# A change to a kernel

A Trainium2 kernel in Tile. Each change is traced through the code before it is run; then its result is given, and at the end why.

## The inputs

From the reference program:

~~~python
D_MODEL = 1024
BATCH = 1
SEQ = 1024
DEPTH = 2
DEC_BATCH = 1
DEC_SEQ = 32
PAST_LEN = 512
CHUNK = 64
N_A_LAYERS = DEPTH // 2
N_B_LAYERS = DEPTH - N_A_LAYERS
NH_A = 4
DK_A = 128
DV_A = 256
QK_A = NH_A * DK_A
V_A = NH_A * DV_A
CONV_W = 4
MLSTM_CHUNK = CHUNK
IN_A = 2 * QK_A + 2 * V_A + 2 * NH_A
NH_B = 16
NKV_B = 4
HD_B = 64
GQ_B = NH_B // NKV_B
KV_W = NKV_B * HD_B
N_PREV_CHUNKS = 8
BAND = N_PREV_CHUNKS * CHUNK
MAX_REL = 128
N_REL = 2 * MAX_REL + 1
D_FF = 4 * D_MODEL
ALPHA = (2 * DEPTH) ** 0.25
BETA = (8 * DEPTH) ** -0.25
LN_EPS = 1e-5
HEAD_NORM_EPS = 1e-6
kernel_name = 'yoco_mlstm_chunkband_stream_step'
~~~

The reference program's inputs, by name, type and shape:

~~~text
x_prompt: float32 [1, 1024, 1024]
x_sample: float32 [1, 32, 1024]
c_prompt: float32 [1, 1024]
c_sample: float32 [1, 1024]
state_conv: float32 [1, 1, 3, 1024]
state_C: float32 [1, 1, 4, 256, 128]
state_n: float32 [1, 1, 4, 128]
state_m: float32 [1, 1, 4]
cache_k: float32 [1, 512, 4, 64]
cache_v: float32 [1, 512, 4, 64]
w_ada: float32 [2, 1024, 6144]
b_ada: float32 [2, 6144]
ln_g: float32 [2, 2, 1024]
ln_b: float32 [2, 2, 1024]
w_in_a: float32 [1, 1024, 3080]
b_if_a: float32 [1, 8]
conv_w_a: float32 [1, 4, 1024]
conv_b_a: float32 [1, 1024]
mhn_g_a: float32 [1, 4, 256]
w_out_a: float32 [1, 1024, 1024]
w_ada_kv: float32 [1024, 2048]
b_ada_kv: float32 [2048]
w_kv: float32 [1024, 512]
w_q_b: float32 [1, 1024, 1024]
rel_bias_b: float32 [1, 16, 257]
w_out_b: float32 [1, 1024, 1024]
w_up: float32 [2, 1024, 4096]
w_down: float32 [2, 4096, 1024]
~~~

## The kernel

This version passes the check below. Parts that the changes do not touch are left out, as marked.

~~~python
from contextlib import ExitStack
import concourse.bass as bass
import concourse.tile as tile
from concourse import mybir
from concourse.masks import make_identity
from concourse._compat import with_exitstack
F32 = mybir.dt.float32
F32R = mybir.dt.float32r
AF = mybir.ActivationFunctionType
ALU = mybir.AluOpType
PSUM = bass.MemoryType.PSUM
DRAM = bass.MemoryType.DRAM
P = 128
D = 1024
KC = D // P
TP = 1024
# ... lines 17 to 28 left out
def segs(t0, n):
    out = []
    if t0 < TP:
        m = min(t0 + n, TP) - t0
        out.append((0, m, 0))
        if m < n:
            out.append((m, n - m, 1))
    else:
        out.append((0, n, 1))
    return out
class Flow:
    def __init__(self):
        self.tasks = []
    def add(self, gen, wait=0.0, now=False, carry=False):
        self.tasks.append([gen, next(gen) if now else wait, carry])
        return gen
    def tick(self, us=1.0):
        for t in list(self.tasks):
            t[1] -= us
            if t[1] <= 0:
                wait = next(t[0], self)
                if wait is self:
# ... lines 51 to 53 left out
    def finish(self, gen=None):
        for t in list(self.tasks):
            if gen is None or t[0] is gen:
                for _ in t[0]:
                    pass
                self.tasks.remove(t)
@with_exitstack
def trunk_kernel(ctx: ExitStack, tc: tile.TileContext, a, o):
# ... lines 62 to 64 left out
    dr = ctx.enter_context(tc.tile_pool(name="dram", bufs=1, space=DRAM))
    ring = ctx.enter_context(tc.tile_pool(name="ring", bufs=1, reuse_waits="tile"))
    def raw_tile(shape, name):
        return ring.tile(shape, F32, tag="raw", name=name, bufs=3)
# ... lines 69 to 71 left out
    def wtile(name, srcs, ncols=256, pool=None, eng=None, between=None):
        raw = raw_tile([P, 4, ncols], f"raw_{name}")
        for dst, src in srcs(raw):
            nc.sync.dma_start(dst, src)
        if pool is None:
            w = ring.tile([P, 2, 4, ncols], F32R, tag="wc", name=f"w_{name}", bufs=6)
# ... lines 78 to 86 left out
    def proj(ps, n, halves, j, mov):
        nk = 4 * len(halves)
        for k in range(nk):
# ... lines 90 to 94 left out
            nc.tensor.matmul(ps, wl, mov(0, k), start=False, stop=(k == nk - 1))
# ... lines 96 to 139 left out
    def nmt(name):
        return pa.tile([P, 512], F32, tag="nm", name=name, bufs=2)
    bank_n = [0]
    def bank(name):
        bank_n[0] += 1
        return (tpt, nmt, adat, mmt, tpt, nmt, mmt, mmt)[bank_n[0] % 8](name)
    def wc_tile(shape, name):
        return ring.tile(shape, F32, tag="wc", name=name, bufs=6)
# ... lines 148 to 251 left out
    def ada_fix(base, parts):
        for i, kind in parts:
# ... lines 254 to 259 left out
        for cnd in range(2):
# ... lines 261 to 284 left out
    def bias_table(tmp_f):
# ... lines 286 to 295 left out
        for h0 in range(0, 16, 4):
            yield 1.0
            nc.sync.dma_start(bias_d[h0:h0 + 4], bass.AP(e_d.tensor, e_d.offset + 640 * h0 + 63,
# ... lines 299 to 305 left out
        off = hl * UF + k * T + t0
        return U[:, off:off + n]
    def modulate(src, n, scale, shift, dst_h, dst_l, tmp, eng=None):
        nc.scalar.activation(dst_h, src, AF.Identity, bias=shift, scale=scale)
        if eng is None or eng is nc.gpsimd:
# ... lines 311 to 370 left out
    def neglogsig(dst, src):
        nc.scalar.activation(dst, src, AF.Abs)
        nc.scalar.activation(dst, dst, AF.Exp, scale=-1.0)
        nc.scalar.activation(dst, dst, AF.Ln, bias=1.0)
        nc.vector.scalar_tensor_tensor(dst, src, 0.0, dst, op0=ALU.min, op1=ALU.subtract)
# ... lines 376 to 383 left out
    def v_weight(h, half):
        def srcs(raw):
# ... lines 386 to 388 left out
            if h == 0:
                r.append((raw[:, :, 256:264], w_in[r0:r0 + 512, 3072:3080].rearrange("(k p) c -> p k c", p=P)))
# ... lines 391 to 408 left out
    def v_proj(h, after):
        ws = [v_weight(h, half) for half in range(2)]
        vts = []
        for t in range(NT):
# ... lines 413 to 415 left out
            vts.append(v_out(ps, h, t))
# ... lines 417 to 484 left out
    def qk_proj(h, after):
# ... lines 486 to 491 left out
        for j in range(2):
# ... lines 493 to 520 left out
            out.append(y)
# ... lines 522 to 537 left out
    def mlstm(h, qT, kT, vts):
# ... lines 539 to 545 left out
        live = {}
        def geo(c):
            return (CH, c * CH, c * CH) if c < NCK else (TS, TP + 3, TP)
        def scores(c):
            L, yo, to = geo(c)
            if c == NCK:
                cl = raw_tile([P, 2, P], f"cl_{h}")
                nc.sync.dma_start(cl, a["state_C"][0, 0, h].rearrange("(j p) k -> p j k", p=P))
                ps = tpt(f"clp_{h}")
                for j in range(2):
                    nc.tensor.transpose(ps[:, j * P:(j + 1) * P], cl[:, j], ident)
                c0 = A.tile([P, 258], F32, tag="ct", name=f"ct0_{h}", bufs=3)
                nc.vector.tensor_copy(c0[:, :256], ps[:, :256])
                nc.gpsimd.tensor_copy(c0[:, 256:257], n0c[:, h:h + 1])
                live["c0"] = c0
            W = A.tile([P, P], F32, tag="W", name=f"W_{h}_{c}", bufs=3)
            nc.scalar.activation(W[:L, :L], rc[:L, 0, to:to + L], AF.Exp, bias=ae[:L, c, h:h + 1])
            pst = tpt(f"S_{h}_{c}")
            nc.tensor.matmul(pst[:L, :L], kT[:, yo:yo + L], qT[:, yo:yo + L], start=True, stop=True)
            nc.tensor.transpose(pst[:L, 256:256 + P], kT[:, yo:yo + L], ident)
            sT = A.tile([P, P], F32, tag="sT", name=f"sT_{h}_{c}", bufs=2)
            nc.vector.tensor_mul(sT[:L, :L], pst[:L, :L], W[:L, :L])
            qc = None
            if c > 0:
                qc = A.tile([P, P], F32, tag="qc", name=f"qc_{h}_{c}", bufs=2)
                nc.gpsimd.tensor_mul(qc[:, :L], qT[:, yo:yo + L], rc[:, 1, to:to + L])
            kw = A.tile([P, P], F32, tag="kw", name=f"kw_{h}_{c}", bufs=2)
            nc.scalar.activation(kw[:L], pst[:L, 256:256 + P], AF.Copy, scale=W[:L, L - 1:L])
            live[c] = (sT, qc, kw)
        def values(c):
            L, yo, to = geo(c)
            sT, qc, kw = live[c]
            vt = vts[c]
            prev = live["c0"] if c == NCK else ct.get(c - 1)
            num = nmt(f"num_{h}_{c}")
            nc.tensor.matmul(num[:L, :257], sT[:L, :L], vt[:L, :257], start=True, stop=qc is None)
            if qc is not None:
                nc.tensor.matmul(num[:L, :257], qc[:, :L], prev[:, :257], start=False, stop=True)
            cu = nmt(f"cu_{h}_{c}")
            nc.tensor.matmul(cu[:, :257], kw[:L, :], vt[:L, :257], start=True, stop=True)
            cn = ct[c] = A.tile([P, 258], F32, tag="ct", name=f"ct_{h}_{c}", bufs=3)
            if prev is not None:
                nc.vector.scalar_tensor_tensor(cn[:, :257], prev[:, :257], albc[:, h, c:c + 1], cu[:, :257],
                                               op0=ALU.mult, op1=ALU.add)
            else:
                nc.vector.tensor_copy(cn[:, :257], cu[:, :257])
            slot = c % 3
            if slot == 0:
                live["sm"] = A.tile([P, 3, 8], F32, tag="sm", name=f"sm_{h}_{c}", bufs=2)
                if c + 3 > NCK:
                    nc.gpsimd.memset(live["sm"], 1.0)
            sm = live["sm"]
            st = A.tile([P, 6], F32, tag="st", name=f"st_{h}_{c}", bufs=3)
            nc.vector.bn_stats(st[:L], num[:L, :256])
            nc.vector.bn_aggr(sm[:L, slot, 0:2], st[:L])
            hn = live[c] = A.tile([P, 256], F32, tag="hn", name=f"hn_{h}_{c}", bufs=4)
            nc.scalar.copy(hn[:L], num[:L, :256])
            nc.scalar.copy(sm[:L, slot, 2:3], num[:L, 256:257])
            if slot == 2:
                scales(c - 2, sm)
# ... lines 606 to 642 left out
        for i in range(NT + 3):
            if i < NT:
                scores(i)
            if 1 <= i <= NT:
                values(i - 1)
# ... lines 648 to 667 left out
    for _ in xT[0]:
        pass
    for k in range(6, 8):
        ada_mm(k)
    vw.append(v_weight(0, 1))
# ... lines 673 to 675 left out
    for _ in uT[0]:
        pass
    flow.add(small_params(), SP)
    def next_u(bi, k):
        if bi < 2:
            if bi or k > 1:
                next(xT[bi + 1])
                next(uT[bi + 1])
            if k == KC - 1:
                for g in (xT[bi + 1], uT[bi + 1]):
                    for _ in g:
                        pass
# ... lines 688 to 694 left out
        room = ring.tile([P, 2112], F32, tag="wc", name="ada_room", bufs=6)
# ... lines 696 to 708 left out
    for h in range(1, NH):
# ... lines 710 to 716 left out
        qk.append(qk_proj(h, after_qk))
        vts.append(v_proj(h, tick))
# ... lines 719 to 737 left out
    units = [0]
# ... lines 739 to 743 left out
    def after_o():
        flow.tick()
        units[0] += 1
        if units[0] % 4 == 0:
            flow.add(split_heads(*TBS[units[0] // 4 - 1]))
# ... lines 749 to 755 left out
    class Halves:
        def __init__(self, tiles, t0=0, n=T):
# ... lines 758 to 760 left out
        def __getitem__(self, at):
            if at[1] == slice(None):
                return self.part(at[2].start, at[2].stop - at[2].start)
            k, t = at[1], at[2] if len(at) > 2 else slice(0, self.n)
            k0 = k.start if isinstance(k, slice) else k
            i = k0 // 4
            k = slice(k0 - 4 * i, k.stop - 4 * i) if isinstance(k, slice) else k - 4 * i
# ... lines 768 to 784 left out
    def make_layer(acc, pp, uo, cut=None):
        def mm(name):
            return pp(name)
        def modulate_cut(x, t0, n, gb, k, nm):
            tmp = tmp_t([P, 384], f"ut_{nm}")
            tiles = []
            off = 0
            while off < n:
                w = min(n - off, cut - (t0 + off) % cut)
                tiles.append((off, w))
# ... lines 795 to 805 left out
        def norm(ti, ni, nm, w, affine=True, after=None):
            t0, n = TBS[ti]
            x = acc[ti]
            def t2(name):
                return tmp_t([P, 2, n], f"{name}_{nm}")
            def halves(s, name):
                sr = tmp_t([P, 2, n], f"{name}r_{nm}", F32R)
                split(sr[:, 0], sr[:, 1], s[:, 0])
                return sr
            def total(sr, name):
                ps = mm(f"{name}_{nm}")
# ... lines 817 to 848 left out
            for i in range(0, KC, 2):
                nc.vector.tensor_mul(x[:, i:i + 2], x[:, i:i + 2], w2[:, 0:1].broadcast_to([P, 2, n]))
                for k in (i, i + 1):
                    if cut:
                        modulate_cut(x[:, k], t0, n, comb[:, ni, k], k, f"{nm}_{k}")
                        continue
                    for off, m, cnd in segs(t0, n):
                        tmp = tmp_t([P, 384], f"ut_{nm}_{k}_{off}")
# ... lines 857 to 871 left out
        def pieces(t0, n):
# ... lines 873 to 875 left out
            for ti, (b0, bn) in enumerate(TBS):
                lo, hi = max(t0, b0), min(t0 + n, b0 + bn)
                if hi > lo:
                    out.append((lo - t0, hi - lo, acc[ti][:, :, lo - b0:hi - b0]))
# ... lines 880 to 921 left out
        def add_gated(ti, ps, gate, fc):
            for off, m, cnd in segs(*TBS[ti]):
                x = acc[ti][:, fc, off:off + m]
                nc.vector.scalar_tensor_tensor(x, ps[:, off:off + m], gate[:, fc, cnd:cnd + 1], x,
                                               op0=ALU.mult, op1=ALU.add)
        def add_gated_at(t0, n, ps, gate, fc):
            for off, m, x in pieces(t0, n):
                for o, mm_, cnd in segs(t0 + off, m):
                    xs = x[:, fc, o:o + mm_]
                    nc.vector.scalar_tensor_tensor(xs, ps[:, off + o:off + o + mm_], gate[:, fc, cnd:cnd + 1], xs,
                                                   op0=ALU.mult, op1=ALU.add)
        def out_proj(groups, order, wsrc, mov, gate, after_tb, nm, width=None, after_pr=None):
            for gi, grp in enumerate(groups):
                ws = {pr: [wsrc(pr, half) for half in range(2)] for pr in grp}
                for ti in order:
                    n = TBS[ti][1]
                    nn = n if width is None else width[ti]
                    for pr in grp:
                        for j in range(2):
                            ps = mm(f"op_{nm}_{2 * pr + j}_{ti}")
# ... lines 942 to 946 left out
                    if gi == len(groups) - 1:
                        after_tb(ti)
        return mm, norm, norm_out, out_proj, gain_shift, add_gated_at
    QN = T // 4
# ... lines 951 to 974 left out
    def mlp7(L):
# ... lines 976 to 978 left out
        hd = [[dr.tile([7, P, kg, 2, QN], F32, name=f"hd{l}_{g}_{tp}") for tp in range(2)]
# ... lines 980 to 997 left out
        def h_place(pb, tp):
            g = [i for i, (p0, kg) in enumerate(GRP) if p0 <= pb][-1]
            return hd[g][tp][:, :, pb - GRP[g][0]].rearrange("f p l t -> p f (l t)")
        def h_forms(pb, tp, H):
# ... lines 1002 to 1009 left out
            dst = h_place(pb, tp)
            nc.vector.tensor_sub(H[:, 4:6], H[:, 0:3:2], bass.AP(H.tensor, H[:, 1].offset, [H.ap[0], [-QN, 2], [1, QN]]))
            split(hl[:, :, 0], hl[:, :, 1], H[:, 1:5])
            nc.sync.dma_start(dst[:, 0:4], hl.bitcast(F32).rearrange("p f l t -> p f (l t)"))
# ... lines 1014 to 1017 left out
            nc.sync.dma_start(dst[:, 4:7], hm.bitcast(F32).rearrange("p f l t -> p f (l t)"))
# ... lines 1019 to 1069 left out
        def forms(src, kg, nm):
            raw = []
            for i in range(2):
                r = raw_tile([P, kg, 256], f"rdn_{nm}_{i}")
                nc.sync.dma_start(r, src(i))
                raw.append(r)
            out = []
            def pair():
                w = ring.tile([P, 2, 2, kg, P], F32R, tag="wc", name=f"wf_{nm}_{len(out)}", bufs=6)
# ... lines 1079 to 1087 left out
            s1, s2, s3, s4 = (tmp_t([P, kg, P], f"s{i}_{nm}") for i in range(4))
# ... lines 1089 to 1133 left out
        units = [(g, m, [(tp0,), (tp1,)] if g + m == 0 else [(tp0, tp1)]) for g in range(len(grps)) for m in range(4)]
        def dn_forms(i):
            g, m, _ = units[i]
            p0, kg = GRP[g]
            return forms(lambda s_: w_dn[p0 * 256:(p0 + kg) * 256, m * 256:(m + 1) * 256].rearrange(
                "(k s p) c -> s p k c", s=2, p=P)[s_], kg, f"d{l}_{i}")
        seq = L.seq
        jobs = [(n, tp) for n, (pb, tps) in enumerate(seq) for tp in tps]
        makers = [lambda pb=pb: up_forms(pb) for pb, _ in seq] + [lambda i=i: dn_forms(i) for i in range(len(units))]
        preps, got = {}, {}
        def prep(n):
            if n < len(makers):
                preps[n] = makers[n]()
                next(preps[n])
        def advance(n, i):
            if n + 1 in preps and i in (0, 1, 3, 5):
                got[n + 1] = next(preps[n + 1])
# ... lines 1151 to 1160 left out
        def h_load(g, c, hl=None):
            src = hpl[4 * order_p[g] + c]
            if hl is not None:
# ... lines 1164 to 1169 left out
        def dn_plain(g, fc, t0, n):
            ps = mm(f"dn{l}_{g}_{fc}_{t0}")
            proj(ps[:, :n], n, [w_plain(g, fc // 2)], fc % 2, lambda hl, k: hs_p[g, k](hl, t0, n))
            L.add(t0, n, ps, L.gate, fc)
# ... lines 1174 to 1185 left out
        next(tf)
        next(tf)
        rest = L.first[3:]
        for j, pb in enumerate(rest):
            for f in range(2):
# ... lines 1191 to 1197 left out
                    exts[tp1] = ring.tile([P, 2, KG, QN], F32R, tag="wc", name=f"exu_{l}", bufs=6)
# ... lines 1199 to 1202 left out
                for n in {2: (1,), 3: (1,), 4: (1,), 5: (1,), 6: (1,), 7: (1,), 8: (0,), 9: (0,), 11: (0, 2),
                          12: (2,), 13: (2, 0)}.get(at, ()):
                    if n < 2:
                        next(tfs[n], None)
                    else:
                        got[0] = next(preps[0])
# ... lines 1209 to 1214 left out
        def fill(g, into, most=99):
            kg = GRP[g][1]
            while want and len(rooms.free) >= kg and most:
                most -= 1
                if g >= len(GRP) - 3:
                    late = g == len(GRP) - 1 or g == len(GRP) - 2 and len(into) < 10
                    rooms.free.sort(key=lambda r: any(r[0] is t for t in f4s[:3]) == late)
                tp, f = want.pop(0)
                into[tp, f] = rooms.load(hd[g][tp][f], kg)
        def unit(g, m, phases, ws, step, after):
            kg = GRP[g][1]
            for tps in phases:
                ps = {}
                for i, (w, f, b, c, q) in enumerate(PRODS):
# ... lines 1229 to 1241 left out
                    if tps is phases[-1]:
                        step(i)
        prep(1)
        got[0] = next(preps[0])
# ... lines 1246 to 1280 left out
        if not NW:
            assert not first_h
            L.down()
            for g in range(8):
                if g < 7:
                    for pr in range(4):
# ... lines 1287 to 1294 left out
                        for fc in (2 * pr, 2 * pr + 1):
                            for t0, n in TBS if g else blocks_p:
                                dn_plain(g, fc, t0, n)
                else:
                    for pr in range(4):
                        w_plain(g, pr)
                    for t0, n in L.blocks:
                        for fc in range(KC):
                            dn_plain(g, fc, t0, n)
# ... lines 1304 to 1311 left out
        with tc.manual_schedule(engines={mybir.EngineType.PE}):
            for i, (g, m, phases) in enumerate(units):
# ... lines 1314 to 1317 left out
                    rooms.add(ring.tile([P, KG, 2, QN], F32R, tag="wc", name=f"fx_w{l}", bufs=6))
# ... lines 1319 to 1340 left out
        for t0, n in L.blocks:
            for fc in range(KC):
                ps = mm(f"dn{l}_{fc}_{t0}")
                proj(ps[:, :n], n, [ws[fc // 2]], fc % 2, lambda hl, k: hs[k][:, hl, t0:t0 + n])
                L.add(t0, n, ps, L.gate, fc)
# ... lines 1346 to 1359 left out
    mm, norm, _, out_proj, _, add_gated_at = make_layer(acc, bank, uap)
# ... lines 1361 to 1379 left out
    h_cm.__exit__(None, None, None)
    def ada_some():
        yield from ada_cols(a["w_ada_kv"], 0, 96, 8, mm, tmp_t, ADA_B)
    def ada_rest():
        yield from ada_wide(a["w_ada"][1], 0, 48, 24, mm, tmp_t, wc_tile, ADA_W)
        yield from bias_table(tmp_t)
        yield from ada_wide(a["w_ada"][1], 3 * D, 72, 24, mm, tmp_t, wc_tile, ADA_W)
        yield from ada_wide(a["w_ada_kv"], D, 104, 8, mm, tmp_t, wc_tile, ADA_W)
        ada_fix(48, [(1, "sc"), (2, "g"), (4, "sc"), (5, "g")])
        ada_fix(96, [(1, "sc")])
        combine(1, lng(1), lnb(1), ada_part(1, 1), ada_part(1, 0))
        combine(2, lng(2), lnb(2), ada_part(1, 4), ada_part(1, 3))
    class L0:
        wups = wup0
        l, nw, pace, alloc, add, gate = 0, 0, 480, mm, add_gated_at, ada_part(0, 5)
        blocks = TBS
        pairs, quarters = (0, 1), (0, 1, 2, 3)
        first = FIRST
        seq = [(pb, (1,) if pb in FIRST else (0, 1)) for pb in SEQ]
        def u(hl, k, q):
            return uap(hl, k, q * QN, QN)
        def ready(i):
            flow.finish(norms[fwd[i]])
        def rows(k, n, hl):
            return U[:, hl * UF + k * T:hl * UF + (k + n) * T].rearrange("p (k t) -> p k t", t=T)
        def u4(hl, tp, kap, q):
            t0 = (2 * tp + q) * QN
            return L0.rows(4 * kap, 4, hl)[:, :, t0:t0 + QN]
        def strips(i):
            tp = L0.pairs[0]
            return L0.rows(2 * i % KC, 2, 2 * i // KC)[:, :, 2 * tp * QN:2 * (tp + 1) * QN]
        def half(c):
            return L0.rows(2 * c, 2, 0)
        def scratch(i):
            t = accp0.tile([P, 2, 2, KG, QN], F32R, tag=f"acc{i}", name=f"TF0_{i}")
            return [[t[:, n, hl] for hl in range(2)] for n in range(2)]
        def reload(m):
            i = m // 2
            if m % 2 == 0:
                acc["all"].tiles[i] = acc_half0(i, "ACX")
            k = m % 2 * 2
            nc.sync.dma_start(acc["all"].tiles[i][:, k:k + 2], xsp[3][:, 4 * i + k:4 * i + k + 2])
        def seven():
            norms["ada"] = flow.add(ada_some())
        def down():
            flow.finish(norms["ada"])
            norms["ada"] = flow.add(ada_rest(), carry=True)
        def after(blk):
            t0, n = blk
            ti = TBS.index(blk)
            flow.finish(norms["ada"])
            norms[ti] = flow.add(norm(ti, 1, f"n01_{ti}", W01[ti], False, lambda ti: acc_dma(
                xsp[1][:, :, t0:t0 + n], acc[ti], True)), now=NOW)
    mlp7(L0)
    qo_cm, QOT = [], []
    def qo(c):
        return QOT[c // 6][:, :, :, c % 6, :]
    wq = a["w_q_b"][0]
    for gi, grp in enumerate(((0, 1, 2), (3,))):
        ws = {pr: [wblock(f"q{pr}_{half}", wq, 512 * half, 256 * pr) for half in range(2)] for pr in grp}
        for ti, (t0, n) in enumerate(TBS):
            if gi == 0:
                flow.finish(norms[ti])
                if ti == 1:
                    flow.finish(norms[2])
                    acc_cm0.__exit__(None, None, None)
                qo_cm.append(tc.tile_pool(name=f"qo{ti}", bufs=1, reuse_waits="tile"))
                QOT.append(qo_cm[ti].__enter__().tile([P, 2, 2, 6 if ti < 2 else 5, 256], F32R, name=f"QO{ti}"))
                if ti == 2:
                    nc.vector.memset(qo(16)[:, :, :, 128:256].bitcast(F32), 0.0)
            for fc in [f for pr in grp for f in (2 * pr, 2 * pr + 1)]:
                g, r = fc // 2, 2 * (fc % 2)
                gp, e = g // 2, g % 2
                ps = mm(f"q_{fc}_{t0}")
                proj(ps[:, :n], n, ws[fc // 2], fc % 2, lambda hl, k: uap(hl, k, t0, n))
                for hd in range(2):
                    for off, m, cnd in segs(t0, n):
                        if cnd == 0:
                            dst = QOT[ti][:, e, gp, 0:m // 64, (r + hd) * 64:(r + hd + 1) * 64]
                            src = ps[64 * hd:64 * hd + 64, off:off + m].rearrange("p (c i) -> p c i", i=64)
# ... lines 1460 to 1466 stand in the diff
    up_cm.__exit__(None, None, None)
    NKEY = TP + 512 + TS
    kv_cm = tc.tile_pool(name="kv", bufs=1, side="right", reuse_waits="tile")
    kvp = kv_cm.__enter__()
    kk = [kvp.tile([P, 4, NKEY], F32R, name=f"k{i}") for i in range(2)]
    V = kvp.tile([P, 13, 256], F32, name="V")
    wkv = [[wblock(f"kv{pr}_{half}", a["w_kv"], 512 * half, 256 * pr) for half in range(2)] for pr in range(2)]
    KCOPY = [(nc.scalar.copy, nc.scalar.copy), (nc.vector.tensor_copy, nc.vector.tensor_copy)]
    def put_keys(src, m, pos, nm, wait=0.0):
        kd = [tmp_t([P, 256], f"kd{i}_{nm}", F32R) for i in range(2)]
        nc.scalar.copy(kd[0][:m], src)
        nc.vector.tensor_sub(kd[1][:m], src, kd[0][:m].bitcast(F32))
        yield wait
        ps = bank(f"kt_{nm}").rearrange("p (i b t) -> p i b t", i=2, b=2)
        for i in range(2):
            for b in range(2):
                nc.tensor.transpose(ps[:, i, b, :m], kd[i][:m, b * P:(b + 1) * P].bitcast(F32), ident[:m, :m])
        for i in range(2):
            for g0 in range(2):
                for half in range(2):
                    dst = kk[i][64 * half:64 * half + 64, g0::2, pos:pos + m]
                    KCOPY[i][half != g0](dst, ps[64 * g0:64 * g0 + 64, i, :, :m])
    ck, cv = a["cache_k"][0].rearrange("s g d -> s (g d)"), a["cache_v"][0].rearrange("s g d -> s (g d)")
    kvss = cp.tile([P, 2, KC, 2], F32, name="kvss")
    kvsc, kvsh = kvss[:, 0], kvss[:, 1]
    for cnd in range(2):
        nc.vector.tensor_mul(kvsc[:, :, cnd], lng(1), ada[:, 104:112, cnd])
        nc.vector.tensor_mul(kvsh[:, :, cnd], lnb(1), ada[:, 104:112, cnd])
        nc.vector.tensor_add(kvsh[:, :, cnd], kvsh[:, :, cnd], ada[:, 96:104, cnd])
    def kv_input(t):
        m = P if t < NT - 1 else TS
        cnd = 0 if t < NT - 1 else 1
        xr = raw_tile([P, KC, P], f"x1_{t}")
        nc.sync.dma_start(xr[:, :, :m], xsp[1][:, :, t * P:t * P + m])
        uk = ring.tile([P, 2, KC, P], F32R, tag="wc", name=f"uk_{t}", bufs=6)
        if m < P:
            nc.vector.memset(uk.bitcast(F32), 0.0)
        x = xr[:, :, :m]
        nc.gpsimd.tensor_mul(x, x, kvsc[:, :, cnd:cnd + 1].broadcast_to([P, KC, m]))
        nc.vector.tensor_add(x, x, kvsh[:, :, cnd:cnd + 1].broadcast_to([P, KC, m]))
        split(uk[:, 0, :, :m], uk[:, 1, :, :m], x)
        return uk
    uks = [kv_input(0), kv_input(1)]
    def cached_keys(t):
        cr = tmp_t([P, 256], f"ck_{t}")
        nc.sync.dma_start(cr, ck[t * P:(t + 1) * P])
        nc.sync.dma_start(V[:, 8 + t], cv[t * P:(t + 1) * P])
        yield 3.0
        yield from put_keys(cr, P, TP + t * P, f"c{t}", 2.0)
    at_cm = tc.tile_pool(name="attn", bufs=1, reuse_waits="tile")
    at = at_cm.__enter__()
    bias, sbias = [], []
    def bias_load(i):
        nb, ns = ((3, 0), (3, 0), (2, 1), (0, 3))[i]
        bt = ring.tile([P, 2112], F32, tag="wc", name=f"bias{i}", bufs=6)
        b3 = bt[:, :nb * 576].rearrange("p (b j) -> p b j", j=576) if nb else None
        for hd in range(2 if nb else 0):
            h0 = 2 * len(bias) + hd
            nc.sync.dma_start(b3[64 * hd:64 * hd + 64], bias_d[h0:h0 + 2 * nb - 1:2].rearrange("h i j -> i h j"))
        s3 = bt[:, nb * 576:nb * 576 + ns * 544].rearrange("p (b j) -> p b j", j=544) if ns else None
        for r in range(4 if ns else 0):
            h0 = 4 * len(sbias) + r
            nc.sync.dma_start(s3[32 * r:32 * r + 32],
                              bias_d[h0:h0 + 4 * ns - 3:4, :32, :544].rearrange("h i j -> i h j"))
        bias.extend(b3[:, j] for j in range(nb))
# ... lines 1532 to 1543 stand in the diff
            at.tile([P, 640], F32, tag="p", name=f"p_{nm}", bufs=4)
        if off:
            nc.gpsimd.memset(p[:, :off], 0.0)
        z = p[:, off:off + nk]
        w = parts[0][2]
        np_ = len(parts)
        nc.vector.tensor_tensor_reduce(out=z.rearrange("p (b w) -> p b w", b=np_), in0=s[:, :np_, :w],
                                       in1=bt.rearrange("p (b w) -> p b w", b=np_), op0=ALU.add, op1=ALU.min,
                                       scale=-0.125, scalar=3e38, accum_out=mx[:, 0:1])
        nc.scalar.activation(z, z, AF.Exp, bias=mx[:, 0:1], scale=-1.0, accum_out=mx[:, 1:2])
        return p, z
    def normalize(units, mx):
        n = len(units)
        nc.vector.reciprocal(mx[:, 2, :n], mx[:, 1, :n])
        for i, (_, z) in enumerate(units):
            nc.gpsimd.tensor_scalar(z, z, mx[:, 2, i:i + 1], 1.0, op0=ALU.mult, op1=ALU.mult)
    def transposed(ps_, wid, e, nm):
        nt = (wid + P - 1) // P
        nq = len(ps_) * P
        pt_sb = ring.tile([P, 5, 256], F32, tag="wc", name=f"pT_{nm}_{e}", bufs=6)
        for j0 in range(0, nt, 2):
            pt = psT.tile([P, 2, 256], F32, tag="pt", name=f"pt_{nm}_{e}_{j0}", bufs=3)
            js = range(j0, min(nt, j0 + 2))
            for j in js:
                kp = min(P, wid - j * P)
                for pr in range(len(ps_)):
                    nc.tensor.transpose(pt[:kp, j - j0, pr * P:(pr + 1) * P], ps_[pr][:, j * P:j * P + kp], ident)
            if wid >= (js[-1] + 1) * P:
                jss = [(j0, len(js), P)]
            else:
                jss = [(j, 1, min(P, wid - j * P)) for j in js]
            for j, m, kp in jss:
                dst, src = pt_sb[:kp, j:j + m, :nq], pt[:kp, j - j0:j - j0 + m, :nq]
                ncopy[0] += 1
                if ncopy[0] % 2:
                    nc.scalar.copy(dst, src)
                else:
                    nc.vector.tensor_copy(dst, src)
            yield pt_sb
    ncopy = [0]
    def weighted_values(gp, pts, nq, wid, vt0, dst, nm):
# ... lines 1585 to 1590 stand in the diff
                nc.tensor.matmul(pv[64 * e:64 * e + 64, :nq], V[:kp, vt0 + j, g * 64:(g + 1) * 64], pts[e][:kp, j, :nq],
                                 start=(j == 0), stop=(j == nt - 1))
        hi, lo, src = dst(0), dst(1), pv[:, :nq]
        if nq < 256:
            src = src.rearrange("p (r i) -> p r i", i=TS)
        nc.scalar.copy(hi, src)
        nc.vector.tensor_sub(lo, src, hi.bitcast(F32))
    class Group:
        def __init__(self, gp, c, e):
# ... lines 1600 to 1606 stand in the diff
                self.off = self.k0 % P
# ... lines 1608 to 1620 stand in the diff
        def values(self):
            if self.c < 16:
# ... lines 1623 to 1629 stand in the diff
    wo_pre = {}
    def wo_block(pr, half):
        cols = wo[:, 256 * pr:256 * pr + 256]
        return wtile(f"ob{pr}_{half}", lambda raw: [
            (raw[64 * e:64 * e + 64], cols[(2 * half + e) * 256:(2 * half + e + 1) * 256].rearrange(
                "(r d) c -> d r c", d=64)) for e in range(2)])
    wide, slim = (8, 12, 13, 14, 15, 9, 10, 11), ((7, 6, 5, 4, 16, 3, 2, 1, 0), (16, 7, 6, 5, 4, 3, 2, 1, 0))
    todo = []
    for gp in range(2):
        for i in range(17):
            c = slim[gp][i // 2] if i % 2 else wide[i // 2] if i < 16 else slim[gp][8]
            if not gp and i < 2:
                c = 7 + i
            todo += [(gp, c, e, gp and e and i in (8, 11)) for e in range(2)]
    def near_bias(e):
        b = raw_tile([P, 2, 512], f"near_{e}")
        for hd in range(2):
            nc.sync.dma_start(b[64 * hd:64 * hd + 64],
                              bias_d[4 * e + hd:4 * e + hd + 3:2, :, 64:576].rearrange("h i j -> i h j"))
# ... lines 1649 to 1654 stand in the diff
            normalize(groups[0].units, groups[0].mx)
    for t in range(NT):
        if t in (0, 1, 3, 4):
            flow.add(cached_keys((0, 1, 3, 4).index(t)))
        if t >= NT - 2:
            early(t - NT + 2)
        m = P if t < NT - 1 else TS
        uk = uks[t]
        pk = [bank(f"kv{i}_{t}")[:, :256] for i in range(2)]
        for i in range(2):
            for k in range(KC):
                w = wkv[i][k // 4]
                nc.tensor.matmul(pk[i], uk[:, 0, k], w[:, 0, k % 4], start=(k == 0), stop=False)
                nc.tensor.matmul(pk[i], uk[:, 0, k], w[:, 1, k % 4], start=False, stop=False)
                nc.tensor.matmul(pk[i], uk[:, 1, k], w[:, 0, k % 4], start=False, stop=(k == KC - 1))
            if i == 0:
                flow.tick()
        vi = t if t < NT - 1 else 12
        nc.scalar.copy(V[:m, vi], pk[1][:m])
        flow.add(put_keys(pk[0][:m], m, t * P if t < NT - 1 else TP + 512, f"n{t}"))
        flow.tick()
        if t >= 4:
            ks = tmp_t([P, 256], f"ks_{t}")
            nc.scalar.copy(ks[:m], pk[0][:m])
            dk, dv = (o["k_p"], o["v_p"]) if t < NT - 1 else (o["k_s"], o["v_s"])
            r0 = (t - 4) * P if t < NT - 1 else 0
            nc.sync.dma_start(dk[0, r0:r0 + m].rearrange("s g d -> s (g d)"), ks[:m])
            nc.sync.dma_start(dv[0, r0:r0 + m].rearrange("s g d -> s (g d)"), V[:m, vi])
        if t + 2 < NT:
            uks.append(kv_input(t + 2))
        if t == NT - 3:
            near.update({e: near_bias(e) for e in range(2)})
        if t >= NT - 3:
            bias_load(t - NT + 3)
    flow.finish()
    near.clear()
    nun[0] = 4
    ps0.__exit__(None, None, None)
    bias_load(3)
    psT_cm = tc.tile_pool(name="psT", bufs=1, space=PSUM, reuse_waits="tile")
    psT = psT_cm.__enter__()
# ... lines 1696 to 1719 stand in the diff
                wo_pre[0, len(wo_pre)] = wo_block(0, len(wo_pre))
    psT_cm.__exit__(None, None, None)
    at_cm.__exit__(None, None, None)
    kv_cm.__exit__(None, None, None)
    def more_wo(ti):
        if ti:
            for half in range(2):
                wo_pre[3 - ti, half] = wo_block(3 - ti, half)
    acc_cm1 = tc.tile_pool(name="acc1", bufs=1, side="right", reuse_waits="tile")
    accp = acc_cm1.__enter__()
    def acc_half(i, name):
        return accp.tile([P, 4, T], F32, tag=f"acc{i}", name=f"{name}{i}")
    acc = open_acc(acc_half)
    for ti in rev:
        t0, n = TBS[ti]
        acc_dma(xsp[1][:, :, t0:t0 + n], acc[ti])
        more_wo(ti)
    u2_cm, u2p, u2 = [], {}, {}
    def open_u2(pr):
        u2_cm.append(tc.tile_pool(name=f"u2p{pr}", bufs=1, side="right", reuse_waits="tile"))
        u2p[pr] = u2_cm[-1].__enter__()
        u2[pr] = u2p[pr].tile([P, 2, KC, 2 * QN], F32R, tag="u2", name=f"u2_{pr}")
    def u2ap(hl, k, t0, n):
        pr, t = divmod(t0, 2 * QN)
        return u2[pr][:, hl, k, t:t + n]
    open_u2(1)
    psD_cm = tc.tile_pool(name="psD", bufs=1, space=PSUM, reuse_waits="tile")
    psD = psD_cm.__enter__()
    mm, norm, norm_out, out_proj, gain_shift, add_gated_at = make_layer(
        acc, lambda name: psD.tile([P, 512], F32, tag="mm", name=name, bufs=8), u2ap, 2 * QN)
    def wo_get(pr, half):
        return wo_pre.pop((pr, half), None) or wo_block(pr, half)
    def o_mov(hl, k, ti):
        return QOT[ti][:, hl, k // 4, :, (k % 4) * 64:(k % 4 + 1) * 64]
    def end_out1(ti):
        t0, n = TBS[ti]
        norms[ti] = flow.add(norm(ti, 2, f"n10_{ti}", W10[ti], True, lambda ti: acc_dma(
            xsp[2][:, :, t0:t0 + n], acc[ti], True)), now=NOW)
        qo_cm[ti].__exit__(None, None, None)
        if ti == 1:
            open_u2(0)
    for ti in rev:
        for k in range(KC):
            gain_shift(ti, 1, k)
    wup1 = {}
    def early_up(ti, pr):
        if ti == rev[-1] and pr:
            wup1[FIRST[pr - 1]] = up_weights(1, FIRST[pr - 1])
    out_proj([(0,), (1, 2, 3)], rev, wo_get, o_mov, ada_part(1, 2), end_out1, "b", width=[384, 384, 320],
             after_pr=early_up)
    class L1:
        wups = wup1
        l, nw, pace, alloc, add, gate = 1, 14, 64, mm, add_gated_at, ada_part(1, 5)
        blocks = [(0, 288), (288, 256), (544, 256), (800, 256)]
        pairs, quarters = (1, 0), (3, 2, 1, 0)
        first = FIRST
        seq = [(pb, (0,) if pb in FIRST else (1, 0)) for pb in SEQ]
        def u(hl, k, q):
            return u2[q // 2][:, hl, k, q % 2 * QN:(q % 2 + 1) * QN]
        def ready(i):
            flow.finish(norms[rev[i]])
        def u4(hl, tp, kap, q):
            return u2[tp][:, hl, 4 * kap:4 * kap + 4, q * QN:(q + 1) * QN]
        def scratch(i):
            t = accp.tile([P, 2, 2, KG, QN], F32R, tag=f"acc{i}", name=f"TF{i}")
            return [[t[:, n, hl] for hl in range(2)] for n in range(2)]
        def reload(m):
            i = m // 2
            if m % 2 == 0:
                acc["all"].tiles[i] = acc_half(i, "ACX")
            k = m % 2 * 2
            nc.sync.dma_start(acc["all"].tiles[i][:, k:k + 2], xsp[2][:, 4 * i + k:4 * i + k + 2])
        def rooms(pr):
            t = u2p[pr].tile([P, 4, KG, 2, QN], F32R, tag="u2", name=f"fx_{pr}")
            return [t[:, i] for i in range(4)]
        def seven():
            pass
        def end(f4p):
            yb = u2p[0].tile([P, 8, D], F32, tag="u2", name="yb")
            L1.ybuf = [yb[:, i] for i in range(8)]
# ... lines 1800 to 1803 left out
        def put_out(t, m, yr, hf):
            for off, n, cnd in segs(t, m):
                dst = o["y_sample"][0, t + off - TP:t + off - TP + n] if cnd else o["y_prompt"][0, t:t + n]
                nc.sync.dma_start(dst[:, 512 * hf:512 * hf + 512], yr[off:off + n, 512 * hf:512 * hf + 512])
# ... lines 1808 to 1847 left out
~~~

## The check

Each version is built for the chip and then run in the instruction-level simulator with its race detector on. The run must end, and the outputs must be finite and agree with the reference within bounds. A version can fail by a data race, a semaphore race, a deadlock, NaN or inf, wrong values, a read of memory that it has not written, or a refusal by the build. The simulator fills memory that was never written with NaN and refuses most reads of bytes that still belong to an earlier tile. Tile gives a tile its slot at its first write; tiles of one tag take their slots in the order in which the code first writes them, while other ready work may be reordered; a deadlock over slots is found when the kernel is built.

## Change 1, to the kernel above

~~~diff
--- before.py
+++ after.py
@@ -1460,7 +1460,8 @@
                         else:
                             dst = qo(16)[:, e, gp, (r + hd) * 32:(r + hd + 1) * 32]
                             src = ps[64 * hd:64 * hd + 64, off:off + m]
-                        hi, lo = dst[64 * hd:64 * hd + 64], dst[64 - 64 * hd:128 - 64 * hd]
+                        h0 = 0 if cnd else 64 * (fc % 2)
+                        hi, lo = dst[h0:h0 + 64], dst[64 - h0:128 - h0]
                         nc.scalar.copy(hi, src)
                         nc.vector.tensor_sub(lo, src, hi.bitcast(F32))
                 flow.tick(n / 96)
@@ -1532,12 +1533,12 @@
         sbias.extend(s3[:, j] for j in range(ns))
     nun, near, groups = [7], {}, {}
     bank_n[0] += 6
-    def softmax_unit(qst, g, k0, nk, bt, off, mx, nm):
-        s = bank(f"s_{nm}")[:, None] if near else psT.tile([P, 2, 512], F32, tag="s", name=f"s_{nm}", bufs=2)
-        parts = [(0, 0, nk)] if nk <= 512 else [(0, 0, nk // 2), (1, nk // 2, nk // 2)]
-        for b, j0, w in parts:
-            for i in range(2):
-                nc.tensor.matmul(s[:, b, :w], qst, kk[i][:, g, k0 + j0:k0 + j0 + w], start=(i == 0), stop=(i == 1))
+    def key_parts(nk):
+        return [(0, 0, nk)] if nk <= 512 else [(0, 0, nk // 2), (1, nk // 2, nk // 2)]
+    def score_tile(nm):
+        return bank(f"s_{nm}")[:, None] if near else psT.tile([P, 2, 512], F32, tag="s", name=f"s_{nm}", bufs=2)
+    def softmax_unit(s, nk, bt, off, mx, nm):
+        parts = key_parts(nk)
         nun[0] += 1
         i = nun[0] % 12
         p = tmp_t([P, 640], f"p_{nm}") if i < 5 else raw_tile([P, 640], f"p_{nm}") if i < 8 else \
@@ -1585,6 +1586,8 @@
         nt = (wid + P - 1) // P
         pv = psT.tile([P, 256], F32, tag="pv", name=f"pv_{nm}", bufs=1)
         for j in range(nt):
+            if j and j == (nt + 1) // 2:
+                yield
             kp = min(P, wid - j * P)
             for e in range(2):
                 g = 2 * gp + e
@@ -1600,7 +1603,7 @@
             self.gp, self.c, self.e, self.g = gp, c, e, 2 * gp + e
             self.nm = f"{gp}_{c}"
             self.mx = at.tile([P, 3, 2], F32, tag="mx", name=f"mx_{self.nm}_{e}", bufs=6)
-            self.units = []
+            self.units, self.ss = [], []
             self.n = 2 if c < 16 else 1
             if c < 16:
                 self.nk, self.k0 = min(c + 1, 9) * 64, max(0, c - 8) * 64
@@ -1608,13 +1611,34 @@
                 self.wid, self.vt0 = self.off + self.nk, (self.k0 - self.off) // P
             else:
                 self.nk, self.k0, self.off, self.wid, self.vt0 = 544, TP, 0, 544, 8
+        def key_products(self, pr, i, rows=slice(0, P)):
+            if pr == len(self.ss):
+                self.ss.append(score_tile(f"{self.nm}_{self.e}{pr}"))
+            for b, j0, w in key_parts(self.nk):
+                nc.tensor.matmul(self.ss[pr][:, b, :w], qo(self.c)[rows, self.e, self.gp, pr * P:(pr + 1) * P],
+                                 kk[i][rows, self.g, self.k0 + j0:self.k0 + j0 + w], start=(i == 0), stop=(i == 1))
+        def high(self):
+            self.key_products(0, 0)
+        def low(self):
+            if self.n == 1 or near:
+                for pr in range(self.n):
+                    if pr:
+                        self.key_products(pr, 0)
+                    self.key_products(pr, 1)
+                return
+            self.key_products(1, 0)
+            for b, j0, w in key_parts(self.nk):
+                for pr in range(2):
+                    r = slice(64 * pr, 64 * pr + 64)
+                    nc.tensor.matmul(self.ss[pr][:, b, :w], qo(self.c)[r, self.e, self.gp, pr * P:(pr + 1) * P],
+                                     kk[1][r, self.g, self.k0 + j0:self.k0 + j0 + w], start=False, stop=True)
         def scores(self, pr):
             if pr >= self.n:
                 return
             bt = near[self.e][:, pr] if near else \
                 bias[2 * self.g + pr][:, 576 - self.nk:] if self.c < 16 else sbias[self.g]
-            self.units.append(softmax_unit(qo(self.c)[:, self.e, self.gp, pr * P:(pr + 1) * P], self.g, self.k0, self.nk,
-                                           bt, self.off, self.mx[:, :, pr], f"{self.nm}_{self.e}{pr}"))
+            self.units.append(softmax_unit(self.ss[pr], self.nk, bt, self.off, self.mx[:, :, pr],
+                                           f"{self.nm}_{self.e}{pr}"))
         def turn(self):
             for pts[self.gp, self.c, self.e] in transposed([p for p, _ in self.units], self.wid, self.e, self.nm):
                 yield
@@ -1623,7 +1647,7 @@
                 dst = lambda hl: qo(self.c)[:, hl, self.gp, :]
             else:
                 dst = lambda hl: qo(16)[:, hl, self.gp, :].rearrange("p (r i) -> p r i", i=64)[:, :, :TS]
-            weighted_values(self.gp, [pts[self.gp, self.c, i] for i in range(2)], self.n * P, self.wid, self.vt0, dst,
+            return weighted_values(self.gp, [pts[self.gp, self.c, i] for i in range(2)], self.n * P, self.wid, self.vt0, dst,
                             self.nm)
     pts = {}
     wo = a["w_out_b"][0]
@@ -1649,6 +1673,8 @@
         return b
     def early(n):
         groups[n] = Group(*todo[n][:3])
+        groups[n].high()
+        groups[n].low()
         for pr in range(2):
             groups[n].scores(pr)
         if n:
@@ -1696,24 +1722,29 @@
     with tc.manual_schedule(engines={mybir.EngineType.PE}):
         act_order = tc.manual_schedule(engines={mybir.EngineType.PE, mybir.EngineType.Activation})
         act_order.__enter__()
-        for n in range(2, len(todo) + 4):
+        vals = iter(())
+        for n in range(2, len(todo) + 5):
             if n == 6:
                 act_order.__exit__(None, None, None)
             new, done = n if n < len(todo) else None, groups.pop(n - 4, None)
             old = groups.get(n - 2 if n < 4 else n - 3) if n != 4 else None
             if new is not None:
                 groups[n] = Group(*todo[n][:3])
-                groups[n].scores(0)
+                groups[n].high()
             if n == 4:
-                groups[1].values()
+                for _ in groups[1].values():
+                    pass
             if done and done.e and n > 5:
-                done.values()
+                vals = done.values()
             if groups.get(n - 1):
                 normalize(groups[n - 1].units, groups[n - 1].mx)
             turn = old.turn() if old else iter(())
             next(turn, None)
             if new is not None:
-                groups[n].scores(1)
+                groups[n].low()
+                for pr in range(2):
+                    groups[n].scores(pr)
+            next(vals, None)
             for _ in turn:
                 pass
             if new is not None and todo[n][3]:
~~~

### Trace

1. The hunks in order:
- Q placement: `h0 = 0 if cnd else 64 * (fc % 2)` picks the 64 rows of QOT that hold the high part.
- `softmax_unit` loses its matmuls; `key_parts` and `score_tile` are split out (PSUM tag "s", bufs 2, or `bank`).
- `weighted_values` becomes a generator with a `yield` at `j == (nt + 1) // 2` (tags "pv", "wc").
- `Group` gains `ss`, `key_products`, `high` and `low`; `scores` reads `self.ss[pr]`.
- `Group.values` returns the generator.
- `early` calls `high` and `low` first.
- The main loop gets `vals`, one more trip, and moves the value products after `low`.

2. Does the new Q row order match `low`? Column block `pr` is `(r + hd) * 64 // 128` with `r = 2 * (fc % 2)`, so `pr = fc % 2` and the high part is at rows `64 * pr`. `low` uses `r = slice(64 * pr, 64 * pr + 64)` with `kk[1]`, which gives high Q times low K. `put_keys` fills both halves of `kk[i]` with the same keys (`for half in range(2)`), so the full products are unaffected by the swap. Only low times low is dropped for n = 2 outside the `near` branch, a second-order rounding term. For c = 16, `n == 1` takes full products. The values hold.

3. Operands of `tensor_sub(lo, src, hi)`: for fc odd and hd = 0, src starts at PSUM partition 0 and hi at SBUF partition 64. The Trainium skill's Vector engine page ties the refusal and the hang to two SBUF inputs in different quadrants; here only one input is in SBUF. One PSUM tensor input is within the PSUM limit. No fault is shown.

4. Do the half-row products collide in a bank? An "s" tile is [P, 2, 512] F32, 4096 bytes, two banks. Two of them take 4 banks, three "pt" of 2048 bytes take 3, and "pv" takes 1: eight banks. In `low`, rows 0-63 write `ss[0]` and rows 64-127 write `ss[1]`, which are different tiles. Each bank sees a full-row product and then one row half that shares rows with it. The first product has `start=True`, the second `start=False, stop=True`. Closed by the separate `self.ss[pr]` tiles.

5. `early(0)` and `early(1)`: `near` is filled at `t == NT - 3`, before `early` at NT-2. Here c = 7, so nk = 512 and there is one part. `bank(...)[:, None]` has one block, and index b = 0 fits. `low` takes the `near` branch, computing (0,1), (1,0), (1,1), so both tiles are started and stopped before `scores`. It closes.

6. Tag "s" in the loop: group n needs both slots of group n-1. `scores(0)` and `scores(1)` of n-1 are fed by `low` of n-1, earlier on PE than `high` of n, so the waits point backward. The p tiles are first written later than they were, while turns still run at n-3; three older groups hold 6 of the 12 places in `nun[0] % 12`. No cycle in that.

7. Generator trips. n = 4: `for _ in groups[1].values()` runs to the end. n = 7: `done` is group 3, e = 1, and `vals` is made; `next(vals)` runs the first half. n = 8: the next call runs the second half and the writes of `hi` and `lo`. n = 9: a new `vals` is made. The last pair has c = 0, so nt = 1 and its generator runs to the end at n = len + 3, before the last trip, n = len + 4, so nothing is dropped.

8. Do the "wc" slots allow the longer life of the pT tiles? `transposed` takes `ring.tile([P, 5, 256], F32, tag="wc", ..., bufs=6)`. The bias tables use the same tag: `bias_load` 0, 1, 2 run at t = NT-3 to NT-1, and `bias_load(3)` runs before the loop. That is four slots.

9. Are those four still live at n = 7? The counts `((3, 0), (3, 0), (2, 1), (0, 3))` put bias[0..2] in tile 0, bias[3..5] in tile 1, bias[6..7] and sbias[0] in tile 2, and sbias[1..3] in tile 3. For gp = 0, g = 0 and 1 use bias[0..3], with many groups to come; gp = 1 uses bias[4..7]. c = 16 comes at i = 9 (`slim[0][4]`), n = 18 and 19, which reads sbias[0] and sbias[1]. All four are live, so 6 - 4 = 2 slots remain for pT tiles.

10. Running the slots before the change: n = 5 turns group 2, n = 6 turns group 3 (both slots full). At n = 7 `done.values()` came ahead of `next(turn, None)`, freeing both before pT of group 4. Two slots sufficed.

11. After the change, at n = 7, the PE order under `tc.manual_schedule(engines={mybir.EngineType.PE})` is: `high` of 7; transposes (4, j0=0); `low` of 7; first half of the values of groups 2 and 3; the remaining transposes of 4. Group 4 is i = 2, c = `wide[1]` = 12: nk = 576, k0 = 256, off = 0, wid = 576, nt = 5, so j0 = 0, 2, 4. That fills three "pt" tiles, exactly `bufs=3`. Their copies write `pt_sb` of group 4, which has no slot: pT of 2 and 3 are read by both halves, through `pts[e][:kp, j, :nq]` with j = 3, 4 after the `yield`.

12. At n = 8 the PE order is: `high` of 8; transposes (5, j0=0); `low` of 8; `next(vals, None)` with the second half. Transpose (5, 0) needs a fourth "pt" tile, which needs the copy of (4, 0) done. That copy needs a "wc" slot, freed only by the second half of values (2, 3). The second half stands behind transpose (5, 0) on the same PE queue. Could something else free a slot? The biases are live (step 9), and the key inputs and key/value weights are done anyway; the limit of six already counts only tiles in use. The ring closes: PE, pt, copy, pT slot, PE.

13. Could the scheduler reorder out of it? PE is held to the written order, the exit of `act_order` has freed only Activation of its two engines, and the copies cannot run without a slot on either engine. The circle does not depend on timing.

14. Weighing: Q placement, row halves and early scores show no fault. The slot circle at n = 7 and 8 is met on every schedule while tiles are being given slots, before any value is computed. The forecast is a deadlock over the "wc" slots, found at build.

Verdict before the run: it deadlocks (chance of passing: 8 in 100).

### Result

The version deadlocked.

~~~text
DeadlockException: Deadlock detected!
Tile pT_0_12_0_15736 (needed by I-15742, InstTensorCopy from kernel.py::1580) is waiting for a slot of tag 'wc' of pool 'ring' (bufs=6); all of that tag's slots are held by bias0_15350, bias1_15438, bias2_15529, bias3_15550, pT_0_8_0_15666, pT_0_8_1_15703.
Tile pt_0_12_1_0_15778 (needed by I-15779, InstMatmult from kernel.py::1571) is waiting for a slot of tag 'pt' of pool 'psT' (bufs=3); all of that tag's slots are held by pt_0_12_0_0_15737, pt_0_12_0_2_15760, pt_0_12_0_4_15766.
If the tiles on a line above must be live at the same time, raise bufs= for their tag or give some of them another tag.
[cut]
~~~

## Trying a fix

Steps 11 and 12 found this fault: pT_0_12_0 lacks a "wc" slot while pT_0_8_0 and pT_0_8_1 await the second value half, queued behind pt_0_12_1_0, itself blocked by three full "pt" slots. Each half must precede its trip's first transposes.

~~~diff
--- before.py
+++ after.py
@@ -1737,4 +1737,5 @@
             if done and done.e and n > 5:
                 vals = done.values()
+            next(vals, None)
             if groups.get(n - 1):
                 normalize(groups[n - 1].units, groups[n - 1].mx)
@@ -1745,5 +1746,4 @@
                 for pr in range(2):
                     groups[n].scores(pr)
-            next(vals, None)
             for _ in turn:
                 pass
~~~

At n = 8 the second half now precedes transpose (5, 0), so both old pT slots free, group 4's copies run and "pt" drains. The halves stay in separate trips. At the second output-weight block, n = 57, pT 52, 53 and 54 may fill the tag, but the half at n = 58 frees two slots before more are needed. Remaining risks are the raw and scratch tiles behind left-out helpers, and values never yet computed in the half-row products. Chance of passing: 82 in 100.

The patched version passed the check.

The pass confirms that slots are freed in time and values stay within bounds; the patched version was not run on a chip. It cures the fault, with slightly more order than needed. "Each half must precede" is too strong: at n = 7 the three "pt" tiles fit, so the code needs only the second half moved, though no run tested that alone. The patch gives up value products between `low` and the remaining transposes.

## Why change 1 failed

The rule, from the code and the message: a reader that frees a slot must not be ordered behind work that needs the slot. PE is in `tc.manual_schedule`, so no other PE work could pass the blocked transpose. Before the change `done.values()` ran whole ahead of `next(turn, None)`, which freed both pT tiles before the turn's copies asked for one.

On a chip. The build stops while the instructions are being ordered, so no program exists and nothing reaches a chip.

The trace in hindsight. The forecast was right. Steps 11 and 12 decided it, with 9 and 10 giving the count of two "wc" slots for pT tiles, and these hold. The result settles the doubt of steps 9 and 12: the message names the four bias tables and the two pT tiles of groups 2 and 3 as the holders of all six "wc" slots. The Q placement, row halves and moved scores (steps 2 to 6) also stand in the patched version, so its pass supports those closures in the simulator.

To carry over. When the last reader of a pooled tile is split or moved later on an engine held to written order, count the tag's slots still held and check whether an earlier instruction on that engine needs, directly or through work on other engines, the slot that reader would free.
